# A change to a kernel

A Trainium2 kernel in raw Bass. Each change is traced through the code before it is run; then its result is given, and at the end why.

## The inputs

From the reference program:

~~~python
D_MODEL = 1024
BATCH = 1
SEQ = 256
DEPTH = 1
CHUNK = 64
N_LEFT_CHUNKS = 8
BAND = (N_LEFT_CHUNKS + 1) * CHUNK
ATT_HEADS = 8
HEAD_DIM = 64
ATT_WIDTH = ATT_HEADS * HEAD_DIM
MAX_REL = 128
SGU_BLOCK = 128
SGU_GROUPS = 8
SGU_WIDTH = 512
SGU_GROUP_DIM = SGU_WIDTH // SGU_GROUPS
IN_WIDTH = 3 * ATT_WIDTH + 2 * SGU_WIDTH
N_BRANCHES = 2
N_EXPERTS = 32
TOP_K = 4
D_EXPERT = D_MODEL
SWIGLU_LIMIT = 7.0
SWIGLU_ALPHA = 1.702
EXPERT_BLOCK = 256
N_MOD = 6
EPS = 1e-6
kernel_name = "hybrid_chunk_attn_gmlp_moe_block"
_drawn_inputs = setup_inputs
def setup_inputs(seed: int = 0) -> dict:
    key = jax.random.key(seed)
    ks = jax.random.split(key, 26)
    L, D = DEPTH, D_MODEL
    def nrm(k, shape, scale):
        return jax.random.normal(k, shape, jnp.float32) * scale
    return {
        "x": nrm(ks[0], (BATCH, SEQ, D), 1.0),
        "c": nrm(ks[1], (BATCH, D), 1.0),
        "w_ada": nrm(ks[2], (L, D, N_MOD * D), D ** -0.5),
        "b_ada": nrm(ks[3], (L, N_MOD * D), 0.02),
        "g_pre_mix": 1.0 + nrm(ks[4], (L, D), 0.05),
        "g_post_mix": 1.0 + nrm(ks[5], (L, D), 0.05),
        "w_in": nrm(ks[6], (L, D, IN_WIDTH), D ** -0.5),
        "rel_bias": nrm(ks[7], (L, ATT_HEADS, 2 * MAX_REL + 1), 0.5),
        "sgu_ln_g": 1.0 + nrm(ks[8], (L, SGU_WIDTH), 0.05),
        "sgu_ln_b": nrm(ks[9], (L, SGU_WIDTH), 0.02),
        "w_spatial": nrm(ks[10], (L, SGU_GROUPS, SGU_BLOCK, SGU_BLOCK), 0.5 * SGU_BLOCK ** -0.5),
        "b_spatial": 1.0 + nrm(ks[11], (L, SGU_GROUPS, SGU_BLOCK), 0.1),
        "w_branch_a": nrm(ks[12], (L, ATT_WIDTH, D), ATT_WIDTH ** -0.5),
        "w_branch_b": nrm(ks[13], (L, SGU_WIDTH, D), SGU_WIDTH ** -0.5),
        "w_gate": nrm(ks[14], (L, D, N_BRANCHES * D), D ** -0.5),
        "b_gate": nrm(ks[15], (L, N_BRANCHES * D), 0.02),
        "w_out": nrm(ks[16], (L, D, D), D ** -0.5),
        "g_pre_ffn": 1.0 + nrm(ks[17], (L, D), 0.05),
        "g_post_ffn": 1.0 + nrm(ks[18], (L, D), 0.05),
        "w_router": nrm(ks[19], (L, D, N_EXPERTS), D ** -0.5),
        "b_router": nrm(ks[20], (L, N_EXPERTS), 0.01),
        "w_gate_up": nrm(ks[21], (L, N_EXPERTS, D, 2 * D_EXPERT), D ** -0.5),
        "b_gate_up": nrm(ks[22], (L, N_EXPERTS, 2 * D_EXPERT), 0.02),
        "w_down": nrm(ks[23], (L, N_EXPERTS, D_EXPERT, D), D_EXPERT ** -0.5),
        "b_down": nrm(ks[24], (L, N_EXPERTS, D), 0.02),
    }
def setup_inputs(seed=0):
    import zlib
    import numpy as np
    out = dict(_drawn_inputs(seed))
    spreads = {}
    factors = {'b_gate': 4.127, 'b_gate_up': 6.096, 'b_down': 8.0, 'sgu_ln_g': 3.2, 'sgu_ln_b': 3.494}
    for name, (base, spread) in spreads.items():
        noise = np.random.default_rng([zlib.crc32(name.encode()), seed]).standard_normal(out[name].shape)
        drawn = base * np.exp(spread * noise) if base else spread * noise
        out[name] = __import__('jax').numpy.asarray(drawn.astype(out[name].dtype))
    for name, factor in factors.items():
        out[name] = (out[name] * factor).astype(out[name].dtype)
    return out
~~~

## The kernel

This version passes the check below. Parts that the changes do not touch are left out, as marked.

~~~python
from contextlib import ExitStack
import concourse.bass as bass
from concourse import mybir
ALU = mybir.AluOpType
ACT = mybir.ActivationFunctionType
F32 = mybir.dt.float32
I32 = mybir.dt.int32
BF16 = mybir.dt.bfloat16
AX = mybir.AxisListType
P = 128
TOK, D = 256, 1024
TT = TOK // P
KD = D // P
AW = 512
KA = AW // P
HEADS, HD = 8, 64
NREL = 257
GROUPS = 8
NMOD = 6
NEXP, TOPK = 32, 4
# ... lines 21 to 26 left out
LIMIT, ALPHA, EPS = 7.0, 1.702, 1e-6
# ... lines 28 to 30 left out
BW = 3 * P
# ... lines 32 to 42 stand in the diff
RUN = (NEXP - FIXED) // 4
# ... lines 44 to 46 left out
def page_of(name, part=0, half=0):
    return [n for n, pg in enumerate(PAGES) if pg[1:] == (name, part, half)][0]
def consumed(n):
# ... lines 50 to 61 stand in the diff
    with ExitStack() as ctx:
# ... lines 63 to 66 left out
        def sem(name):
            return ctx.enter_context(nc.semaphore(name))
        arena = sb("arena", [P, 11 * PAGE])
        def page(n, cols=PAGE):
            return arena[:, n * PAGE:n * PAGE + cols]
# ... lines 72 to 78 stand in the diff
        qT = part(at6, KA * TOK).rearrange("p (m t) -> p m t", m=KA)
        kT = part(at6 + 1024, KA * TOK).rearrange("p (m t) -> p m t", m=KA)
        v_sb = part(at6 + 2048, TT * AW).rearrange("p (t w) -> p t w", t=TT)
# ... lines 82 to 85 left out
        bias = part(at7, HEADS * TOK).rearrange("p (h k) -> p h k", h=HEADS)
        ybT = part(at7 + 2048, KA * TOK).rearrange("p (m t) -> p m t", m=KA)
        bsb = part(at7 + 3072, KA * P).rearrange("p (m t) -> p m t", m=KA)
        at8 = 8 * PAGE
        x_sb = part(at8, TT * D).rearrange("p (t d) -> p t d", t=TT)
        hT = part(at8 + 2048, KD * TOK).rearrange("p (k t) -> p k t", k=KD)
        mergedT = hT
        gates = part(at8 + 4096, 2 * KD * TOK).rearrange("p (m t) -> p m t", m=2 * KD)
        shift = part(at8 + 8192, D)
        scale = part(at8 + 9216, D)
        gain1 = part(at8 + 10240, D)
# ... lines 97 to 110 stand in the diff
        iota = sb("iota", [P, TOK])
        rank = sb("rank", [P, TT, NEXP])
        gate_tab = sb("gate_tab", [P, TT, NEXP])
# ... lines 114 to 119 stand in the diff
        pick = sb("pick", [96 + NBR, NBR, TB])
        work = sb("work", [P, 3200])
        prob = work[:, 0:2 * BW].rearrange("p (b k) -> p b k", b=2)
# ... lines 123 to 125 left out
        wr = work[:, 2176:2176 + KD * NEXP].rearrange("p (k e) -> p k e", k=KD)
        before = work[:, 2432:2432 + P]
        wr_shift = work[:, 2560:2560 + KD * NEXP].rearrange("p (k e) -> p k e", k=KD)
        scale_col = work[:, 2816:2816 + KD]
        shift_col = work[:, 2824:2824 + KD]
        squares = [work[:, 1664:2176], work[:, 2688:3200]]
        brow = work[0:HEADS, 0:BW]
# ... lines 133 to 146 left out
        small = sb("small", [P, 352])
        c_act = small[:, 0:8]
# ... lines 149 to 154 left out
        rstd = small[:, 60:68]
# ... lines 156 to 158 left out
        nmax = small[:, 88:92].rearrange("p (b s) -> p b s", b=2)
        psm = small[:, 92:96].rearrange("p (b s) -> p b s", b=2)
# ... lines 161 to 166 stand in the diff
        r1 = small[:, 344:352]
        wr_shift_sum = small[:, 296:328]
        expert_rank = small[0:NEXP, 136:137]
        UP, TOKS, TURN = (0, 1), 2, 3
        pp = psum("pp", [P, 4, 512])
        po = psum("po", [P, 4, 512])
        bias_rows = nc.dram_tensor("bias_rows", [HEADS, BW], F32)
# ... lines 174 to 181 stand in the diff
        s_gain = [sem(f"s_gain{i}") for i in range(4)]
        s_gspill, s_places, s_gback = sem("s_gspill"), sem("s_places"), sem("s_gback")
        s_const, s_pool, s_flip = sem("s_const"), sem("s_pool"), sem("s_flip")
# ... lines 185 to 191 stand in the diff
        s_score, s_soft, s_exp, s_prob = sem("s_score"), sem("s_soft"), sem("s_exp"), sem("s_prob")
        s_pT, s_pTev, s_pv, s_ya = sem("s_pT"), sem("s_pTev"), sem("s_pv"), sem("s_ya")
        s_br, s_mg, s_merged = sem("s_br"), sem("s_mg"), sem("s_merged")
        s_wo0 = sem("s_wo0")
        s_wo, s_sqh, s_ug = sem("s_wo"), sem("s_sqh"), sem("s_ug")
        s_x1, s_sqx, s_h2 = sem("s_x1"), sem("s_sqx"), sem("s_h2")
        s_hm, s_hr, s_r2, s_part, s_rms = sem("s_hm"), sem("s_hr"), sem("s_r2"), sem("s_part"), sem("s_rms")
        s_wr2, s_rconst = sem("s_wr2"), sem("s_rconst")
# ... lines 200 to 240 left out
        def page_k(n, k):
            cols = D if PAGES[n][1] in ("ada", "wo", "ba", "bb") else AW
            return page(n % RING)[:, k * cols:(k + 1) * cols]
        def page_landed(eng, n):
# ... lines 245 to 275 stand in the diff
                    sp.dma_start(bgu[bias_rows_of(slot, hh), :, :], bgu_v[e]).then_inc(s_bgu[slot], 16)
# ... lines 277 to 279 left out
            for n in range(len(PAGES)):
# ... lines 281 to 288 left out
                                     b_down[0][:, j * 512:(j + 1) * 512]).then_inc(s_bd, 16)
# ... lines 290 to 295 stand in the diff
                sp.dma_start(dlo_w[slot].rearrange("p (g r) d -> p g (r d)", r=2),
# ... lines 297 to 360 left out
        def _(pool):
# ... lines 362 to 377 left out
            for group in range(4):
                pool.wait_ge(s_const, 3 + group)
                rows = bias_rows_of(group // 2, group % 2)
                g.tensor_copy(pick[rows, :, :], ident[rows, rows].rearrange("r (i a) -> r i a", a=1).to_broadcast(
                    [NBR, NBR, TB])).then_inc(s_const, 1)
            pool.wait_ge(s_brow, 16)
            g.tensor_copy(brow[:, 0:P - 1], brow[:, P - 1:P].to_broadcast([HEADS, P - 1])).then_inc(s_bfill, 1)
            pool.wait_ge(s_bfill, 1)
            pool.dma_start(bias_rows[:, :], brow).then_inc(s_brows, 16)
# ... lines 387 to 407 stand in the diff
                                ALU.add).then_inc(s_merged, 1)
            pool.wait_ge(s_gspill, 16)
            g.memset(grids, -1.0).then_inc(s_pool, 1)
            pool.wait_ge(s_pool, 5)
            g.iota(key_add, pattern=[[-1, NEXP]], base=NEXP - 1, channel_multiplier=0,
                   allow_small_or_imprecise_dtypes=True).then_inc(s_pool, 1)
# ... lines 414 to 422 left out
            for t in range(TT):
                for half in range(2):
                    cols = slice(half * 512, half * 512 + 512)
                    pool.wait_ge(s_x1, 2 * t + half + 1)
                    g.tensor_tensor(h_sb[:, t, cols], x_sb[:, t, cols], scale[:, cols], ALU.mult).then_inc(s_hm, 1)
                for half in range(2):
                    cols = slice(half * 512, half * 512 + 512)
                    pool.wait_ge(s_hr, 2 * t + half + 1)
                    g.tensor_tensor(h_sb[:, t, cols], h_sb[:, t, cols], shift[:, cols], ALU.add).then_inc(s_h2, 1)
# ... lines 432 to 447 stand in the diff
                act.wait_ge(s_proj, bank + 1)
                a.activation(dst, pp[:, bank % 4, :], func, **kw).then_inc(s_projev, 1)
                bank += 1
# ... lines 451 to 463 stand in the diff
                evac(wsT[:, 4 * b:4 * b + 4, :].rearrange("p g t -> p (g t)"), ACT.Copy)
            for b in range(2):
# ... lines 466 to 484 stand in the diff
                act.wait_ge(s_soft, h + 1)
                a.activation(prob[:, h % 2, 0:P], prob[:, h % 2, 0:P], ACT.Exp, bias=nmax[:, h % 2, 0:1],
                             accum_out=psm[:, h % 2, 0:1])
                a.activation(prob[:, h % 2, P:BW], prob[:, h % 2, P:BW], ACT.Exp, bias=nmax[:, h % 2, 1:2],
# ... lines 489 to 494 stand in the diff
                        act.wait_ge(s_proj, bank + 1)
                    ins = a.activation(gates[:, m, :], pp[:, bank % 4, i * TOK:(i + 1) * TOK], ACT.Sigmoid,
                                       bias=bg_col[:, m:m + 1])
                ins.then_inc(s_projev, 1)
# ... lines 499 to 594 left out
        def _(dve):
            v = nc.vector
            chain = 0
            def link(ins):
                nonlocal chain
                chain += 1
# ... lines 601 to 664 stand in the diff
            dve.wait_ge(s_lnsq, 1)
            link(v.reciprocal(rstd[:, 2:4], rms[:, 2:4]))
            for t in range(TT):
                v.tensor_scalar(vv[:, t, :], vv[:, t, :], meanvar[:, t, 0:1], rstd[:, 2 + t:3 + t],
                                ALU.subtract, ALU.mult).then_inc(s_lnn, 1)
# ... lines 670 to 679 left out
            def normalise(h):
# ... lines 681 to 683 left out
                v.tensor_scalar(prob[:, h % 2, P:BW], prob[:, h % 2, P:BW], prc[:, h % 2, 1:2], None,
                                ALU.mult).then_inc(s_prob, 1)
            def heads_out(m):
# ... lines 687 to 701 stand in the diff
                dst = prob[:, 1, 0:TOK]
                link(v.tensor_tensor(dst.rearrange("p (b t) -> p b t", b=TT), src,
                                     bsb[:, m:m + 1, :].to_broadcast([P, TT, P]), ALU.add))
                v.tensor_tensor(ybT[:, m, :], ybT[:, m, :], dst, ALU.mult).then_inc(s_yb, 1)
                dve.wait_ge(s_yb, m + 1)
            for h in range(HEADS):
                if h + 1 < HEADS:
                    scores_bias(h + 1)
# ... lines 710 to 722 stand in the diff
                dve.wait_ge(s_sqh, 2 * t + half + 1)
                v.tensor_tensor(h_sb[:, t, cols], po[:, 2 * t + half, :], gain1[:, cols], ALU.mult).then_inc(s_ug, 1)
            def first_part(t, which, first, signal):
                dve.wait_ge(signal, 2 * t + 1)
                v.tensor_scalar(part_ms[:, 2 * which + t:2 * which + t + 1], ssq[:, first + 2 * t:first + 1 + 2 * t], EPS,
                                None, ALU.add).then_inc(s_part, 1)
# ... lines 729 to 747 left out
            def choose(t):
# ... lines 749 to 752 left out
                v.tensor_scalar(r1[:, t:t + 1], top8[:, t, 0:1], -1.0, None, ALU.mult).then_inc(s_ngm, 1)
                link(v.memset(top8[:, t, TOPK:8], FILLER))
# ... lines 755 to 761 stand in the diff
            weigh(0, 1)
# ... lines 763 to 867 left out
            for t in range(TT):
# ... lines 869 to 871 left out
                for half in range(2):
                    cols = slice(half * 512, half * 512 + 512)
                    v.scalar_tensor_tensor(out=y_out[:, t, cols], in0=y_out[:, t, cols], scalar=rstd[:, t:t + 1],
                                           in1=x1_back[:, t, cols], op0=ALU.mult, op1=ALU.add).then_inc(s_yo, 1)
        @block.tensor
# ... lines 877 to 901 stand in the diff
                if bank >= 4:
# ... lines 903 to 924 stand in the diff
                for b in range(2):
                    ps = next_bank()
# ... lines 927 to 932 stand in the diff
            def page_rows(name):
                pg = page_of(name)
                page_landed(pe, pg)
                for t in range(TT):
                    ps = next_bank()
                    for k in range(KD):
                        mm = t_.matmul(ps, hT[:, k, t * P:(t + 1) * P], page_k(pg, k), start=(k == 0),
                                       stop=(k == KD - 1))
                    mm.then_inc(s_proj, 1)
            page_T("q")
            pe.wait_ge(s_ws, 16)
            for b in range(2):
                ps = next_bank()
# ... lines 946 to 972 stand in the diff
                            g = 2 * m + r
                            col = (m % 2) * TOK + b * P
# ... lines 975 to 977 left out
                        mm.then_inc(s_sgu, 1)
# ... lines 979 to 986 stand in the diff
                t_.matmul(po[:, h % 2, P:BW], qT[r:r + HD, m, P:TOK], kT[r:r + HD, m, :], start=True,
# ... lines 988 to 990 left out
            def gate_group(n):
                pg = page_of("gate", n // 2)
# ... lines 993 to 1001 left out
            def branch(m, name, src):
                if m >= 4:
                    pe.wait_ge(s_mg, m - 3)
                else:
                    pe.wait_ge(s_projev, bank - 3 + m)
# ... lines 1007 to 1013 stand in the diff
            def values(h):
# ... lines 1015 to 1017 left out
                r, col = HD * (h % 2), 0
# ... lines 1019 to 1022 left out
                                   probT[:, (1 + b) * P:(2 + b) * P], start=(b == 0), stop=(b == 1))
                mm.then_inc(s_pv, 1)
# ... lines 1025 to 1030 stand in the diff
                    branch(0, "bb", ybT)
                    branch(1, "bb", ybT)
# ... lines 1033 to 1042 left out
            branch(2, "bb", ybT)
# ... lines 1044 to 1049 stand in the diff
                branch(m, "ba", yaT).then_inc(s_br, 1)
# ... lines 1051 to 1066 left out
            def route(t):
                for k in range(KD):
                    if k % 4 == 0:
                        pe.wait_ge(s_x1T, 2 * t + k // 4 + 1)
# ... lines 1071 to 1076 stand in the diff
                    mm = wo_part(0, half, k)
            mm.then_inc(s_wo, 1)
# ... lines 1079 to 1244 left out
~~~

## The check

Each version is built for the chip and then run in the instruction-level simulator with its race detector on. The run must end, and the outputs must be finite and agree with the reference within bounds. A version can fail by a data race, a semaphore race, a deadlock, NaN or inf, wrong values, a read of memory that it has not written, or a refusal by the build. The simulator fills memory that was never written with NaN and refuses most reads of bytes that still belong to an earlier tile.

## Change 1, to the kernel above

~~~diff
--- before.py
+++ after.py
@@ -32,11 +32,11 @@
 PAGE = 4096
 PAIR = 2 * P
 RING = 5
-PAGES = [("dve", "ada", 0, 0), ("dve", "ada", 0, 1), ("dve", "ada", 1, 0), ("dve", "ada", 1, 1)]
-PAGES += [("pe", "q", 0, 0)]
-for _n, _name in enumerate(("k", "v", "vv", "u")):
-    PAGES += [("pe", _name, 0, 0), ("dve", "ada", _n + 2, 0), ("dve", "ada", _n + 2, 1)]
-PAGES += [("pe", "gate", _n, 0) for _n in range(4)]
+PAGES = [("dve", "ada", 0, 0), ("col", "ada", 0, 1), ("dve", "ada", 1, 0), ("col", "ada", 1, 1)]
+PAGES += [("pe", "q", 0, 0), ("pe", "k", 0, 0), ("dve", "ada", 2, 0), ("pe", "v", 0, 0), ("dve", "ada", 2, 1)]
+PAGES += [("pe", "vv", 0, 0), ("dve", "ada", 3, 0), ("pe", "u", 0, 0), ("dve", "ada", 3, 1)]
+for _n in range(4):
+    PAGES += [("pe", "gate", _n, 0), ("dve", "ada", 4 + _n // 2, _n % 2)]
 PAGES += [("pe", "ba", 0, 0), ("pe", "bb", 0, 0), ("pe", "wo", 0, 0), ("pe", "wo", 1, 0)]
 IN_COL = {"q": 0, "k": AW, "v": 2 * AW, "u": 3 * AW, "vv": 4 * AW}
 FIXED = 4
@@ -50,12 +50,14 @@
     who, name, i, _ = PAGES[n]
     if who == "dve":
         return "dve_page", sum(1 for pg in PAGES[:n + 1] if pg[0] == "dve")
+    if who == "col":
+        return "col_page", sum(1 for pg in PAGES[:n + 1] if pg[0] == "col")
     if name in ("ba", "bb"):
         return "branch", KD
     if name == "wo":
         return "wo", TT + 1
-    turns = {"q": 0, "gate": 2 + 4}.get(name, 2)
-    return "proj", 8 + 2 * sum(1 for pg in PAGES[:n + 1] if pg[0] == "pe") + turns
+    turns = {"q": 0, "gate": 3 + i // 3}.get(name, 2)
+    return "proj", 4 + 2 * sum(1 for pg in PAGES[:n + 1] if pg[0] == "pe") + turns
 def block_program(nc, x, c, w_ada, b_ada, g_pre_mix, g_post_mix, w_in, rel_rev, sgu_ln_g, sgu_ln_b,
                   w_spatial, b_spatial, w_branch_a, w_branch_b, w_gate, b_gate, w_out, g_pre_ffn,
                   g_post_ffn, w_router, b_router, w_gate_up, b_gate_up, w_down, b_down, out):
@@ -72,7 +74,7 @@
         def part(start, cols):
             return arena[:, start:start + cols]
         at5 = 5 * PAGE
-        acc = part(at5, 2 * D).rearrange("p (b d) -> p b d", b=2)
+        x_hat = part(at5, TT * D).rearrange("p (t d) -> p t d", t=TT)
         vv = part(at5 + 2048, TT * AW).rearrange("p (t w) -> p t w", t=TT)
         ws = part(at5 + 3072, GROUPS * P).rearrange("p (g s) -> p g s", g=GROUPS)
         at6 = 6 * PAGE
@@ -97,14 +99,15 @@
         yaT = part(at8 + 11264, KA * TOK).rearrange("p (m t) -> p m t", m=KA)
         x1T = part(at8 + 11264, KD * P).rearrange("p (k t) -> p k t", k=KD)
         x_squares = part(at8 + 6144, D)
-        bm = part(at8 + 4096, D)[0:NMOD, :]
-        cb_rows = part(at8 + 5120, P)[0:KD + 2 * KD, :]
+        cb_rows = part(at8 + 5120, P)[0:5 * KD, :]
+        mod_rows = part(at8 + 5248, P)[0:2 * KD, :]
         gu_w = [part(b * 4 * PAGE, 4 * PAGE).rearrange("p (k s f) -> p k s f", k=KD, s=2) for b in range(2)]
         dlo_w = [page(9 - b).rearrange("p (k d) -> p k d", k=4) for b in range(2)]
         dhi_w = page(10).rearrange("p (k d) -> p k d", k=4)
         x1_back = page(0, TT * D).rearrange("p (t d) -> p t d", t=TT)
         y_out = page(1, TT * D).rearrange("p (t d) -> p t d", t=TT)
         h_sb = sb("h_sb", [P, TT, D])
+        acc = h_sb
         gain2 = sb("gain2", [P, D])
         ident = sb("ident", [P, P])
         ones = sb("ones", [P, P])
@@ -114,6 +117,7 @@
         tabs = sb("tabs", [NEXP, 3, NEXP], I32)
         nblk_i, wide_i, expert_i = tabs[:, 0, :], tabs[:, 1, :], tabs[:, 2, :]
         bgu = sb("bgu", [96 + NBR, 2, BR])
+        bm = [bgu[32 * h:32 * h + NMOD, :, :].rearrange("p s f -> p (s f)") for h in range(2)]
         grids = gain2[0:NEXP, 0:16 * NEXP].rearrange("p (n e) -> p n e", e=NEXP)
         key_add, place_rank, key, key_T, larger, at_place, at_place_T = [grids[:, n, :] for n in range(7)]
         values, picked, picked_cols = grids[:, 7:10, :], grids[:, 10:13, :], grids[:, 13:16, :]
@@ -161,6 +165,10 @@
         prc = small[:, 96:100].rearrange("p (b s) -> p b s", b=2)
         eps_col = small[:, 100:101]
         b_rt = small[:, 104:136]
+        mix_gain = small[:, 136:144]
+        ffn_gain = small[:, 144:152]
+        mix_scale = small[:, 152:160]
+        mix_shift = small[:, 160:168]
         logit = small[:, 136:208].rearrange("p (t e) -> p t e", t=TT)
         top8 = small[:, 208:224].rearrange("p (t e) -> p t e", t=TT)
         untaken = small[:, 224:296].rearrange("p (t e) -> p t e", t=TT)
@@ -174,8 +182,9 @@
         gain2_dram = nc.dram_tensor("gain2_dram", [1, D], F32)
         x1_dram = nc.dram_tensor("x1_dram", [P, TT, D], F32)
         s_page = [sem(f"s_page{i}") for i in range(RING)]
-        s_dve_page = sem("s_dve_page")
+        s_dve_page, s_col_page, s_split = sem("s_dve_page"), sem("s_col_page"), sem("s_split")
         s_x, s_c, s_ws, s_bm = sem("s_x"), sem("s_c"), sem("s_ws"), sem("s_bm")
+        s_modrows = sem("s_modrows")
         s_ln, s_bs, s_wr = sem("s_ln"), sem("s_bs"), sem("s_wr")
         s_brow, s_bfill, s_brows, s_bias, s_bmask = (sem("s_brow"), sem("s_bfill"), sem("s_brows"),
                                                      sem("s_bias"), sem("s_bmask"))
@@ -185,7 +194,8 @@
         s_cT, s_csig, s_cact = sem("s_cT"), sem("s_csig"), sem("s_cact")
         s_adasum, s_mod_a, s_mod_v = sem("s_adasum"), sem("s_mod_a"), sem("s_mod_v")
         s_wsm = sem("s_wsm")
-        s_ssx, s_scale, s_h = sem("s_ssx"), sem("s_scale"), sem("s_h")
+        s_ssx, s_xhat, s_xT = sem("s_ssx"), sem("s_xhat"), sem("s_xT")
+        s_mixcol, s_hTa, s_hTv = sem("s_mixcol"), sem("s_hTa"), sem("s_hTv")
         s_proj, s_projev = sem("s_proj"), sem("s_projev")
         s_mv, s_lnsq, s_lnn, s_lng, s_lnd = sem("s_mv"), sem("s_lnsq"), sem("s_lnn"), sem("s_lng"), sem("s_lnd")
         s_sgu, s_yb = sem("s_sgu"), sem("s_yb")
@@ -245,31 +255,32 @@
             eng.wait_ge(s_page[n % RING], 16 * (n // RING + 1))
         def page_free(eng, n):
             signal, count = consumed(n)
-            eng.wait_ge({"dve_page": s_dve_page, "branch": s_br, "wo": s_wo, "proj": s_proj}[signal], count)
+            eng.wait_ge({"dve_page": s_dve_page, "col_page": s_col_page, "branch": s_br, "wo": s_wo, "proj": s_proj}[signal], count)
+        def branch_bank(m):
+            return pp[:, (m + 2) % 4, :]
+        def xT_bank(k):
+            return po[:, k // 2, (k % 2) * TOK:(k % 2 + 1) * TOK]
         block = ctx.enter_context(nc.Block())
         @block.sync
         def _(sp):
             def small_loads(n):
                 if n == 0:
-                    sp.dma_start(brow[:, P - 1:BW], rel_rev[0]).then_inc(s_brow, 16)
-                    sp.dma_start(cb_rows[0:KD, :], c.rearrange("a (k p) -> (a k) p", p=P)).then_inc(s_c, 16)
-                    sp.dma_start(cb_rows[KD:3 * KD, :], b_gate.rearrange("a (k p) -> (a k) p", p=P)).then_inc(s_c, 16)
-                    sp.dma_start(bm, b_ada.rearrange("a (n d) -> (a n) d", d=D)).then_inc(s_bm, 16)
-                if n == 4:
                     sp.dma_start(x_sb, x_v).then_inc(s_x, 16)
-                    sp.dma_start(scale, g_pre_mix[0:1, :].to_broadcast([P, D])).then_inc(s_gain[0], 16)
                 if n == 6:
                     sp.dma_start(ws, w_spatial[0].rearrange("g t s -> t g s")).then_inc(s_ws, 16)
+                if n == 8:
                     sp.dma_start(gain1, g_post_mix[0:1, :].to_broadcast([P, D])).then_inc(s_gain[1], 16)
-                if n == 8:
-                    sp.dma_start(gain2[:], g_post_ffn[0:1, :].to_broadcast([P, D])).then_inc(s_gain[3], 16)
+                if n == 10:
                     sp.dma_start(ln_g, sgu_ln_g[0:1, :].to_broadcast([P, AW])).then_inc(s_ln, 16)
                     sp.dma_start(ln_b, sgu_ln_b[0:1, :].to_broadcast([P, AW])).then_inc(s_ln, 16)
-                    sp.dma_start(wr, w_router[0].rearrange("(k p) e -> p k e", p=P)).then_inc(s_wr, 16)
-                    sp.dma_start(b_rt, b_router[0:1, :].to_broadcast([P, NEXP])).then_inc(s_wr, 16)
                     for r in range(2):
                         sp.dma_start(bsb[HD * r:HD * r + HD, :, :],
                                      bs_v[r:r + 1].to_broadcast([HD, KA, P])).then_inc(s_bs, 16)
+                if n == 14:
+                    sp.dma_start(scale, g_pre_ffn[0:1, :].to_broadcast([P, D])).then_inc(s_gain[2], 16)
+                    sp.dma_start(gain2[:], g_post_ffn[0:1, :].to_broadcast([P, D])).then_inc(s_gain[3], 16)
+                    sp.dma_start(wr, w_router[0].rearrange("(k p) e -> p k e", p=P)).then_inc(s_wr, 16)
+                    sp.dma_start(b_rt, b_router[0:1, :].to_broadcast([P, NEXP])).then_inc(s_wr, 16)
             bs_v = b_spatial[0].rearrange("(m r) t -> r m t", r=2)
             def load_bgu(slot, e):
                 for hh in range(2):
@@ -290,6 +301,12 @@
                 if n >= RING:
                     page_free(sp, n - RING)
                 src = page_src(n)
+                if n == 3:
+                    sp.dma_start(page(n)[:, 0:2 * D].rearrange("p (k n) -> p k n", k=2),
+                                 src[:, 0:2, :]).then_inc(s_split, 16)
+                    sp.dma_start(page(n)[:, 2 * D:4 * D].rearrange("p (k n) -> p k n", k=2),
+                                 src[:, 2:4, :]).then_inc(s_page[n], 16)
+                    continue
                 sp.dma_start(page(n % RING).rearrange("p (k n) -> p k n", k=src.shape[1]),
                              src).then_inc(s_page[n % RING], 16)
             def load_dlo(slot, e):
@@ -387,21 +404,19 @@
             pool.wait_ge(s_brows, 16)
             window = bass.AP(bias_rows, 0, [[1, P], [BW, HEADS], [1, TOK]])
             pool.dma_start(bias_up, window).then_inc(s_bias, 16)
-            pool.wait_ge(s_h, TT)
-            pool.dma_start(scale, g_pre_ffn[0:1, :].to_broadcast([P, D])).then_inc(s_gain[2], 16)
-            pool.wait_ge(s_projev, 12)
+            pool.wait_ge(s_projev, 8)
             g.affine_select(out=wsT, in_=wsT, compare_op=ALU.is_ge, fill=0.0, base=0,
                             pattern=[[0, GROUPS], [1, P]], channel_multiplier=-1).then_inc(s_wsm, 1)
             pool.wait_ge(s_projev, 4)
             g.memset(bias[0:HD, :, TOK - HD:TOK], NEG).then_inc(s_bmask, 1)
-            pool.wait_ge(s_mod_v, 3)
-            pool.dma_start(gain2_dram[:, :], gain2[0:1, :]).then_inc(s_gspill, 16)
             for t in range(TT):
                 pool.wait_ge(s_lnn, t + 1)
                 pool.wait_ge(s_ln, 32)
                 g.tensor_tensor(vv[:, t, :], vv[:, t, :], ln_g, ALU.mult).then_inc(s_lng, 1)
                 pool.wait_ge(s_lng, t + 1)
                 g.tensor_tensor(vv[:, t, :], vv[:, t, :], ln_b, ALU.add).then_inc(s_lnd, 1)
+            pool.wait_ge(s_mod_v, 3)
+            pool.dma_start(gain2_dram[:, :], gain2[0:1, :]).then_inc(s_gspill, 16)
             for m in range(KD):
                 pool.wait_ge(s_mg, m + 1)
                 g.tensor_tensor(mergedT[:, m, :], gates[:, m, :], gates[:, KD + m, :],
@@ -432,16 +447,22 @@
         @block.scalar
         def _(act):
             a = nc.scalar
+            for n, rows in enumerate((c, b_gate[:, 0:D], b_gate[:, D:2 * D], g_pre_mix, g_pre_ffn)):
+                act.dma_start(cb_rows[n * KD:(n + 1) * KD, :],
+                              rows.rearrange("a (k p) -> (a k) p", p=P)).then_inc(s_c, 16)
+            act.dma_start(brow[:, P - 1:BW], rel_rev[0]).then_inc(s_brow, 16)
+            act.dma_start(mod_rows, b_ada[:, 0:2 * D].rearrange("a (k p) -> (a k) p", p=P)).then_inc(s_modrows, 16)
+            for half in range(2):
+                act.dma_start(bm[half], b_ada.rearrange("a (n h d) -> h (a n) d", h=2, d=512)[half]).then_inc(s_bm, 16)
             act.wait_ge(s_cact, 1)
             a.activation(c_sig, c_col, ACT.Sigmoid).then_inc(s_csig, 1)
+            a.preload_act_table(ACT.Sqrt)
             act.wait_ge(s_x, 16)
             for t in range(TT):
                 a.activation(x_squares, x_sb[:, t, :], ACT.Square, accum_out=ssq[:, t:t + 1]).then_inc(s_act, 1)
                 act.wait_ge(s_act, t + 1)
             act.wait_ge(s_pool, 3)
             a.activation(rms[:, 0:2], ssq[:, 0:2], ACT.Sqrt, scale=1.0 / D, bias=eps_col).then_inc(s_ssx, 1)
-            act.wait_ge(s_adasum, 1)
-            a.copy(shift, po[:, 2:4, :].rearrange("p b n -> p (b n)")).then_inc(s_mod_a, 1)
             bank = 0
             def evac(dst, func, n_banks=1, **kw):
                 nonlocal bank
@@ -451,13 +472,12 @@
             def heads(buf, b):
                 return buf[:, 2 * b:2 * b + 2, :].rearrange("p m t -> p (m t)")
             for b in range(4):
+                if b == 3:
+                    act.wait_ge(s_mixcol, 1)
+                    for k in range(KD // 2):
+                        a.activation(hT[:, k, :], xT_bank(k), ACT.Identity, scale=mix_scale[:, k:k + 1],
+                                     bias=mix_shift[:, k:k + 1]).then_inc(s_hTa, 1)
                 evac(bias[:, 2 * b:2 * b + 2, :].rearrange("p h k -> p (h k)"), ACT.Copy)
-            for t in range(TT):
-                for q in range(2):
-                    act.wait_ge(s_proj, bank + 1)
-                    a.copy(hT[:, 4 * q:4 * q + 4, t * P:(t + 1) * P],
-                           pp[:, bank % 4, :].rearrange("p (k t) -> p k t", k=4)).then_inc(s_projev, 1)
-                    bank += 1
             for b in range(2):
                 evac(heads(qT, b), ACT.Copy, scale=float(HD) ** -0.5)
             for b in range(2):
@@ -466,19 +486,18 @@
                 evac(heads(kT, b), ACT.Copy)
             for t in range(TT):
                 evac(v_sb[:, t, :], ACT.Copy)
-            act.wait_ge(s_adasum, 4)
-            act.wait_ge(s_h, TT)
-            a.copy(shift, po[:, 0:2, :].rearrange("p b n -> p (b n)")).then_inc(s_mod_a, 1)
+            def evac_col(col):
+                nonlocal bank
+                act.wait_ge(s_proj, bank + 1)
+                a.copy(col, pp[:, bank % 4, 0:KD]).then_inc(s_projev, 1)
+                bank += 1
             for t in range(TT):
                 evac(vv[:, t, :], ACT.Gelu)
             for b in range(2):
                 evac(heads(ybT, b), ACT.Gelu)
-            for col in (scale_col, shift_col):
-                for q in range(2):
-                    act.wait_ge(s_proj, bank + 1)
-                    a.copy(col[:, 4 * q:4 * q + 4],
-                           pp[:, bank % 4, :].rearrange("p (k t) -> p k t", k=4)[:, :, 0]).then_inc(s_projev, 1)
-                    bank += 1
+            evac_col(shift_col)
+            act.wait_ge(s_adasum, 4)
+            a.copy(shift, po[:, 0:2, :].rearrange("p b n -> p (b n)")).then_inc(s_mod_a, 1)
             act.wait_ge(s_mv, TT)
             a.activation(rms[:, 2:4], meanvar[:, :, 1], ACT.Sqrt, bias=eps_col).then_inc(s_lnsq, 1)
             def softmax_exp(h):
@@ -489,6 +508,8 @@
                              accum_out=psm[:, h % 2, 1:2]).then_inc(s_exp, 1)
             softmax_exp(0)
             for h in range(HEADS):
+                if h == 6:
+                    evac_col(scale_col)
                 for i in range(2):
                     m = 2 * h + i
                     if i == 0:
@@ -601,64 +622,64 @@
                 ins.then_inc(s_dve, 1)
                 dve.wait_ge(s_dve, chain)
             dve.wait_ge(s_cT, 1)
+            v.tensor_copy(mix_gain, pp[:, 0, 3 * KD:4 * KD])
+            v.tensor_copy(ffn_gain, pp[:, 0, 4 * KD:5 * KD])
             v.tensor_copy(cb_col, pp[:, 0, 0:3 * KD]).then_inc(s_cact, 1)
             dve.wait_ge(s_csig, 1)
             v.tensor_tensor(c_act, c_col, c_sig, ALU.mult).then_inc(s_cact, 1)
             dve.wait_ge(s_cact, 2)
-            dve.wait_ge(s_bm, 16)
+            def page_sum(n, half, ks):
+                pg = page_of("ada", n, half)
+                page_landed(dve, pg)
+                for k in ks:
+                    kk = 4 * half + k
+                    if kk == 0:
+                        link(v.tensor_scalar(acc[:, n % 2, :], page_k(pg, k), c_act[:, kk:kk + 1], None, ALU.mult))
+                        for h in range(2 if n >= 2 else 0):
+                            rows, cols = slice(32 * h, 32 * h + NMOD), slice(512 * h, 512 * h + 512)
+                            ins = v.scalar_tensor_tensor(out=acc[rows, n % 2, cols], in0=bm[h],
+                                                         scalar=ident[rows, 32 * h + n:32 * h + n + 1],
+                                                         in1=acc[rows, n % 2, cols], op0=ALU.mult, op1=ALU.add)
+                        if n >= 2:
+                            link(ins)
+                        continue
+                    ins = v.scalar_tensor_tensor(out=acc[:, n % 2, :], in0=page_k(pg, k), scalar=c_act[:, kk:kk + 1],
+                                                 in1=acc[:, n % 2, :], op0=ALU.mult, op1=ALU.add)
+                    if k < 3:
+                        link(ins)
+                    else:
+                        ins.then_inc(s_dve_page, 1)
+                        dve.wait_ge(s_dve_page, consumed(pg)[1])
             def modulation(n):
-                if n >= 2:
-                    dve.wait_ge(s_adasum, n - 1)
+                dve.wait_ge(s_bm, 32)
+                dve.wait_ge(s_adasum, n - 1)
                 for half in range(2):
-                    pg = page_of("ada", n, half)
-                    page_landed(dve, pg)
-                    for k in range(4):
-                        kk = 4 * half + k
-                        if kk == 0:
-                            link(v.tensor_scalar(acc[:, n % 2, :], page_k(pg, k), c_act[:, kk:kk + 1], None, ALU.mult))
-                            link(v.scalar_tensor_tensor(out=acc[0:NMOD, n % 2, :], in0=bm, scalar=ident[0:NMOD, n:n + 1],
-                                                        in1=acc[0:NMOD, n % 2, :], op0=ALU.mult, op1=ALU.add))
-                            continue
-                        ins = v.scalar_tensor_tensor(out=acc[:, n % 2, :], in0=page_k(pg, k), scalar=c_act[:, kk:kk + 1],
-                                                     in1=acc[:, n % 2, :], op0=ALU.mult, op1=ALU.add)
-                        if k < 3:
-                            link(ins)
-                        else:
-                            ins.then_inc(s_dve_page, 1)
-                            dve.wait_ge(s_dve_page, 2 * n + half + 1)
+                    page_sum(n, half, range(4))
             def mod_bank(n):
                 return po[:, 2:4, :] if n % 2 == 0 else po[:, 0:2, :]
             def flat2(ap):
                 return ap.rearrange("p b n -> p (b n)")
-            modulation(0)
-            modulation(1)
             dve.wait_ge(s_ssx, 1)
             link(v.reciprocal(rstd[:, 0:2], rms[:, 0:2]))
-            dve.wait_ge(s_adasum, 2)
-            dve.wait_ge(s_gain[0], 16)
-            v.scalar_tensor_tensor(out=scale, in0=flat2(mod_bank(1)), scalar=1.0, in1=scale,
-                                   op0=ALU.add, op1=ALU.mult).then_inc(s_scale, 1)
-            dve.wait_ge(s_scale, 1)
-            dve.wait_ge(s_mod_a, 1)
-            for t in range(TT):
-                link(v.scalar_tensor_tensor(out=h_sb[:, t, :], in0=x_sb[:, t, :], scalar=rstd[:, t:t + 1], in1=scale,
-                                            op0=ALU.mult, op1=ALU.mult))
-                v.tensor_tensor(h_sb[:, t, :], h_sb[:, t, :], shift, ALU.add).then_inc(s_h, 1)
+            for t in range(TT):
+                v.tensor_scalar(x_hat[:, t, :], x_sb[:, t, :], rstd[:, t:t + 1], None, ALU.mult).then_inc(s_xhat, 1)
+            page_sum(0, 0, range(4))
+            page_sum(1, 0, range(4))
+            dve.wait_ge(s_col_page, 2)
+            v.scalar_tensor_tensor(out=mix_scale, in0=pp[:, 3, KD:2 * KD], scalar=1.0, in1=mix_gain,
+                                   op0=ALU.add, op1=ALU.mult)
+            v.tensor_copy(mix_shift, pp[:, 3, 0:KD]).then_inc(s_mixcol, 1)
+            dve.wait_ge(s_mixcol, 1)
+            dve.wait_ge(s_xT, 1)
+            for k in range(KD // 2, KD):
+                v.tensor_scalar(hT[:, k, :], xT_bank(k), mix_scale[:, k:k + 1], mix_shift[:, k:k + 1],
+                                ALU.mult, ALU.add).then_inc(s_hTv, 1)
             modulation(2)
             dve.wait_ge(s_adasum, 3)
             dve.wait_ge(s_gain[1], 16)
             v.tensor_tensor(gain1, gain1, flat2(mod_bank(2)), ALU.mult).then_inc(s_mod_v, 1)
             modulation(3)
-            modulation(4)
-            dve.wait_ge(s_adasum, 5)
-            dve.wait_ge(s_gain[2], 16)
-            v.scalar_tensor_tensor(out=scale, in0=flat2(mod_bank(4)), scalar=1.0, in1=scale,
-                                   op0=ALU.add, op1=ALU.mult).then_inc(s_mod_v, 1)
-            modulation(5)
-            dve.wait_ge(s_adasum, 6)
-            dve.wait_ge(s_gain[3], 16)
-            v.tensor_tensor(gain2[:], gain2[:], flat2(mod_bank(5)), ALU.mult).then_inc(s_mod_v, 1)
-            dve.wait_ge(s_projev, 18)
+            dve.wait_ge(s_projev, 14)
             for t in range(TT):
                 link(v.bn_stats(stats[:, t, :], vv[:, t, :]))
                 v.bn_aggr(meanvar[:, t, :], stats[:, t, :]).then_inc(s_mv, 1)
@@ -687,15 +708,8 @@
                 dve.wait_ge(s_pv, 2 * m + 2)
                 v.tensor_copy(yaT[:, m, :], po[:, 3, 0:TOK]).then_inc(s_ya, 1)
             scores_bias(0)
-            dve.wait_ge(s_wr, 32)
-            dve.wait_ge(s_projev, 24)
-            def over_experts(col):
-                return col.rearrange("p (k a) -> p k a", a=1).to_broadcast([P, KD, NEXP])
-            link(v.tensor_tensor(wr_shift, wr, over_experts(shift_col), ALU.mult))
-            v.tensor_reduce(wr_shift_sum, wr_shift.rearrange("p k e -> p e k"), AX.X, ALU.add)
-            v.tensor_tensor(wr, wr, over_experts(scale_col), ALU.mult).then_inc(s_wr2, 1)
             dve.wait_ge(s_bs, 32)
-            dve.wait_ge(s_projev, 20)
+            dve.wait_ge(s_projev, 16)
             for m in range(KA):
                 dve.wait_ge(s_sgu, m // 2 + 1)
                 src = po[:, 2 + m // 2, (m % 2) * TOK:(m % 2 + 1) * TOK].rearrange("p (b t) -> p b t", b=TT)
@@ -710,13 +724,32 @@
                 normalise(h)
                 if h >= 2 and h % 2 == 0:
                     heads_out(h // 2 - 1)
+                n, half = 4 + h // 4, h // 2 % 2
+                if h % 4 == 0:
+                    dve.wait_ge(s_adasum, n - 1)
+                page_sum(n, half, range(2 * (h % 2), 2 * (h % 2) + 2))
             heads_out(KA - 1)
+            dve.wait_ge(s_wr, 32)
+            dve.wait_ge(s_projev, 24)
+            link(v.scalar_tensor_tensor(out=scale_col, in0=scale_col, scalar=1.0, in1=ffn_gain, op0=ALU.add, op1=ALU.mult))
+            def over_experts(col):
+                return col.rearrange("p (k a) -> p k a", a=1).to_broadcast([P, KD, NEXP])
+            link(v.tensor_tensor(wr_shift, wr, over_experts(shift_col), ALU.mult))
+            v.tensor_reduce(wr_shift_sum, wr_shift.rearrange("p k e -> p e k"), AX.X, ALU.add)
+            v.tensor_tensor(wr, wr, over_experts(scale_col), ALU.mult).then_inc(s_wr2, 1)
+            dve.wait_ge(s_adasum, 5)
+            dve.wait_ge(s_gain[2], 16)
+            v.scalar_tensor_tensor(out=scale, in0=flat2(mod_bank(4)), scalar=1.0, in1=scale,
+                                   op0=ALU.add, op1=ALU.mult).then_inc(s_mod_v, 1)
+            dve.wait_ge(s_adasum, 6)
+            dve.wait_ge(s_gain[3], 16)
+            v.tensor_tensor(gain2[:], gain2[:], flat2(mod_bank(5)), ALU.mult).then_inc(s_mod_v, 1)
             v.memset(y_sb, 0.0).then_inc(s_zero, 1)
             v.memset(selgT, 0.0).then_inc(s_zero, 1)
             for m in range(KD):
                 dve.wait_ge(s_br, m + 1)
-                v.tensor_tensor(gates[:, m, :], pp[:, m % 4, 0:TOK], gates[:, m, :], ALU.mult)
-                v.tensor_tensor(gates[:, KD + m, :], pp[:, m % 4, TOK:2 * TOK], gates[:, KD + m, :],
+                v.tensor_tensor(gates[:, m, :], branch_bank(m)[:, 0:TOK], gates[:, m, :], ALU.mult)
+                v.tensor_tensor(gates[:, KD + m, :], branch_bank(m)[:, TOK:2 * TOK], gates[:, KD + m, :],
                                 ALU.mult).then_inc(s_mg, 1)
             def weigh(t, half):
                 cols = slice(half * 512, half * 512 + 512)
@@ -755,7 +788,7 @@
                 link(v.match_replace(untaken[:, t, :], top8[:, t, :], logit[:, t, :], TAKEN))
                 v.tensor_tensor(chosen[:, t, :], untaken[:, t, 0:NEXP], logit[:, t, 0:NEXP],
                                 ALU.not_equal).then_inc(s_chosen, 1)
-            dve.wait_ge(s_mod_a, 2)
+            dve.wait_ge(s_mod_a, 1)
             v.memset(logit[:, :, NEXP:NEXP + 8 - TOPK], FILLER)
             weigh(0, 0)
             first_part(0, 0, 2, s_sqh)
@@ -877,25 +910,8 @@
         def _(pe):
             t_ = nc.tensor
             pe.wait_ge(s_const, 1)
-            pe.wait_ge(s_c, 32)
-            t_.transpose(pp[:, 0, 0:3 * KD], cb_rows, ident[0:3 * KD, 0:3 * KD]).then_inc(s_cT, 1)
-            def modulation_sum(n):
-                if n == 0:
-                    pe.wait_ge(s_pool, 2)
-                elif n == 2:
-                    pe.wait_ge(s_mod_a, 1)
-                elif n == 3:
-                    pe.wait_ge(s_scale, 1)
-                elif n == 4:
-                    pe.wait_ge(s_mod_v, 1)
-                elif n == 5:
-                    pe.wait_ge(s_mod_a, 2)
-                pe.wait_ge(s_dve_page, 2 * n + 2)
-                for half in range(2):
-                    mm = t_.matmul(po[:, 2 * (1 - n % 2) + half, :], ones[:], acc[:, n % 2, half * 512:(half + 1) * 512],
-                                   start=True, stop=True)
-                mm.then_inc(s_adasum, 1)
-            modulation_sum(0)
+            pe.wait_ge(s_c, 80)
+            t_.transpose(pp[:, 0, 0:5 * KD], cb_rows, ident[0:5 * KD, 0:5 * KD]).then_inc(s_cT, 1)
             bank = 0
             def next_bank():
                 nonlocal bank
@@ -903,22 +919,60 @@
                     pe.wait_ge(s_projev, bank - 3)
                 bank += 1
                 return pp[:, (bank - 1) % 4, :]
-            pe.wait_ge(s_cact, 1)
-            pe.wait_ge(s_flip, 1)
-            pe.wait_ge(s_bias, 16)
-            for b in range(4):
+            def column_sums(n, at, stop=False):
+                for j in range(KD):
+                    mm = t_.matmul(at[:, j:j + 1], acc[:, n % 2, j * P:(j + 1) * P], ones[:, 0:1], start=False,
+                                   stop=stop and j == KD - 1, skip_group_check=True)
+                return mm
+            def column_products(n, ks, stop=False):
+                pg = page_of("ada", n, 1)
+                for k in ks:
+                    for j in range(KD):
+                        mm = t_.matmul(pp[:, 3, n * KD + j:n * KD + j + 1], page_k(pg, k)[:, j * P:(j + 1) * P],
+                                       c_act[:, 4 + k:5 + k], start=False,
+                                       stop=stop and (k, j) == (3, KD - 1), skip_group_check=True)
+                return mm
+            def flip_heads(b):
+                pe.wait_ge(s_flip, 1)
+                pe.wait_ge(s_bias, 16)
                 t_.matmul(next_bank(), flip, bias_up[:, 2 * b:2 * b + 2, :].rearrange("p h k -> p (h k)"), start=True,
                           stop=True).then_inc(s_proj, 1)
-            modulation_sum(1)
-            for t in range(TT):
-                pe.wait_ge(s_h, t + 1)
-                for q in range(2):
-                    ps = next_bank()
-                    for i in range(4):
-                        mm = t_.transpose(ps[:, i * P:(i + 1) * P], h_sb[:, t, (4 * q + i) * P:(4 * q + i + 1) * P],
-                                          ident[:])
-                    mm.then_inc(s_proj, 1)
-            pe.wait_ge(s_projev, 8)
+            pe.wait_ge(s_modrows, 16)
+            t_.matmul(pp[:, 3, 0:2 * KD], mod_rows, ident[0:2 * KD, 0:2 * KD], start=True, stop=False,
+                      skip_group_check=True)
+            for t in range(TT):
+                pe.wait_ge(s_xhat, t + 1)
+                for k in range(KD):
+                    mm = t_.transpose(xT_bank(k)[:, t * P:(t + 1) * P], x_hat[:, t, k * P:(k + 1) * P], ident[:])
+            mm.then_inc(s_xT, 1)
+            pe.wait_ge(s_pool, 2)
+            pe.wait_ge(s_cact, 2)
+            page_landed(pe, page_of("ada", 0, 1))
+            column_products(0, range(4)).then_inc(s_col_page, 1)
+            pe.wait_ge(s_dve_page, 1)
+            column_sums(0, pp[:, 3, 0:KD]).then_inc(s_adasum, 1)
+            for b in range(3):
+                flip_heads(b)
+            pe.wait_ge(s_split, 16)
+            column_products(1, range(2))
+            pe.wait_ge(s_dve_page, 2)
+            column_sums(1, pp[:, 3, KD:2 * KD]).then_inc(s_adasum, 1)
+            page_landed(pe, page_of("ada", 1, 1))
+            column_products(1, range(2, 4), stop=True).then_inc(s_col_page, 1)
+            pe.wait_ge(s_mixcol, 1)
+            flip_heads(3)
+            def modulation_sum(n):
+                pe.wait_ge(s_dve_page, 2 * n)
+                for half in range(2):
+                    mm = t_.matmul(po[:, 2 * (1 - n % 2) + half, :], ones[:], acc[:, n % 2, half * 512:(half + 1) * 512],
+                                   start=True, stop=True)
+                mm.then_inc(s_adasum, 1)
+            def modulation_column(n):
+                pe.wait_ge(s_dve_page, 2 * n)
+                ps = next_bank()
+                for j in range(KD):
+                    mm = t_.matmul(ps[:, j:j + 1], acc[:, n % 2, j * P:(j + 1) * P], ones[:, 0:1], start=True, stop=True)
+                mm.then_inc(s_proj, 1)
             def page_T(name):
                 pg = page_of(name)
                 page_landed(pe, pg)
@@ -927,6 +981,8 @@
                     for i in range(2):
                         m = 2 * b + i
                         for k in range(KD):
+                            if name == "q" and m == 0:
+                                pe.wait_ge(s_hTa if k < KD // 2 else s_hTv, k % (KD // 2) + 1)
                             mm = t_.matmul(ps[:, i * TOK:(i + 1) * TOK], page_k(pg, k)[:, m * P:(m + 1) * P],
                                            hT[:, k, :], start=(k == 0), stop=(k == KD - 1))
                     mm.then_inc(s_proj, 1)
@@ -946,27 +1002,17 @@
                 for i in range(4):
                     mm = t_.transpose(ps[:, i * P:(i + 1) * P], ws[:, 4 * b + i, :], ident[:])
                 mm.then_inc(s_proj, 1)
-            modulation_sum(2)
             page_T("k")
             page_rows("v")
+            modulation_sum(2)
+            page_rows("vv")
+            page_T("u")
+            modulation_column(3)
             modulation_sum(3)
-            page_rows("vv")
-            modulation_sum(4)
-            page_T("u")
-            modulation_sum(5)
-            pe.wait_ge(s_mod_v, 2)
-            pe.wait_ge(s_mod_a, 2)
-            for rows in (scale, shift):
-                for q in range(2):
-                    ps = next_bank()
-                    for i in range(4):
-                        mm = t_.transpose(ps[:, i * P:(i + 1) * P], rows[:, (4 * q + i) * P:(4 * q + i + 1) * P],
-                                          ident[:])
-                    mm.then_inc(s_proj, 1)
             def spatial():
                 pe.wait_ge(s_lnd, TT)
                 pe.wait_ge(s_wsm, 1)
-                pe.wait_ge(s_mod_v, 2)
+                pe.wait_ge(s_mod_v, 1)
                 for m in range(KA):
                     for r in range(2):
                         for b in range(TT):
@@ -979,8 +1025,8 @@
             def scores(h):
                 m, r = h // 2, HD * (h % 2)
                 if h == 0:
-                    pe.wait_ge(s_projev, 14)
-                    pe.wait_ge(s_mod_v, 3)
+                    pe.wait_ge(s_projev, 10)
+                    pe.wait_ge(s_mod_a, 1)
                 if h >= 2:
                     pe.wait_ge(s_soft, h - 1)
                 t_.matmul(po[:, h % 2, 0:P], qT[r:r + HD, m, 0:P], kT[r:r + HD, m, 0:P], start=True, stop=True)
@@ -1007,7 +1053,7 @@
                 page_landed(pe, page_of(name))
                 half = ("ba", "bb").index(name)
                 for k in range(KA):
-                    mm = t_.matmul(pp[:, m % 4, half * TOK:(half + 1) * TOK],
+                    mm = t_.matmul(branch_bank(m)[:, half * TOK:(half + 1) * TOK],
                                    page_k(page_of(name), k)[:, m * P:(m + 1) * P], src[:, k, :], start=(k == 0),
                                    stop=(k == KA - 1))
                 return mm
@@ -1025,6 +1071,8 @@
             gate_group(0)
             spatial()
             for h in range(HEADS):
+                if h == 5:
+                    modulation_column(4)
                 if h + 1 < HEADS:
                     gate_group(h + 1)
                 else:
@@ -1044,6 +1092,9 @@
             values(HEADS - 1)
             branch(3, "bb", ybT)
             pe.wait_ge(s_ya, KA)
+            modulation_sum(4)
+            pe.wait_ge(s_soft, HEADS)
+            modulation_sum(5)
             for m in range(KD):
                 if m >= 4:
                     branch(m, "bb", ybT)
@@ -1071,6 +1122,7 @@
                     mm = t_.matmul(pp[:, 2 + t, 0:NEXP], x1T[:, k, :], wr[:, k, :], start=(k == 0),
                                    stop=(k == KD - 1), skip_group_check=True)
                 mm.then_inc(s_lg, 1)
+            pe.wait_ge(s_mod_v, 3)
             for k in range(KD):
                 pe.wait_ge(s_merged, k + 1)
                 for half in range(2):
~~~

### Trace

1. Hunks in order.
- `PAGES` and `consumed`: two pages get owner "col", and the order and proj counts change.
- Arena: `x_hat` takes `acc`'s old place, `acc = h_sb`, `cb_rows` grows to 40 rows, `mod_rows` is new, and `bm` becomes two views of `bgu`.
- `small`: four 8-column names at 136 to 168, under `logit`.
- Semaphores: `s_col_page`, `s_split`, `s_modrows`, `s_xhat`, `s_xT`, `s_mixcol`, `s_hTa`, `s_hTv`. `s_scale` and `s_h` go.
- SP: small loads move, and page 3 is split in two.
- Pool: waits become 8 and 4, and the gain2 spill moves after LayerNorm.
- ACT: six kinds of small load, `hT` from `po`, `evac_col`.
- DVE: `page_sum`, `mix_scale`, adaLN sums 4 and 5 inside the head loop, `branch_bank`.
- PE: columns in pp bank 3, transposes in `po`, modulation columns, sums 4 and 5 late.

2. Page counts. Order: 0 ada0, 1 col, 2 ada1, 3 col, 4 q, 5 k, 6 ada2, 7 v, 8 ada2, 9 vv, 10 ada3, 11 u, 12 ada3, 13 gate0, 14 ada4, 15 gate1, 16 ada4, 17 gate2, 18 ada5, 19 gate3, 20 ada5, 21 ba, 22 bb, 23 and 24 wo. PE increments `s_proj`: flips 1-4, q 5-6, ws 7-8, k 9-10, v 11-12, vv 13-14, u 15-16, column 3 at 17, gate groups 0-5 at 18-23 (one bank per group, as the ACT loop evacuates them), column 4 at 24, groups 6-7 at 25-26. `consumed` gives q 6, k 10, v 12, vv 14, u 16, gates 19, 21, 23, 4+18+4=26. All agree.

3. Evacuation order. ACT: bias 4, q 6, wsT 8, k 10, v 12, vv 14, ybT 16, shift column 17, gates 18-23. `if h == 6: evac_col(scale_col)` is 24, then 25 and 26. Waits of 8, 4, 14, 16, 24 and 10 match their data.

4. Branch banks. `bank` is 26 at the first branch, so `bank - 3 + m` = 23+m frees index 22+m, which is bank (m+2)%4. `branch_bank` is the same expression. For m>=4, `s_mg` at m-3 covers the reader four back. Closed.

5. Is bank 3 of `pp` safe as an accumulator? `mod_rows.T @ ident[0:16,0:16]` with start=True writes columns 0-15. Every later product and sum has start=False. The Trainium skill's PSUM page states that such writes accumulate where the bits are set, and no other start falls in bank 3 before `pe.wait_ge(s_mixcol, 1)` precedes `flip_heads(3)`. DVE reads after `s_col_page` 2, the last matmul, and matmuls complete in order. Column n*8+j gets bias, four k chunks from products and four from `acc`: the full sum. Only the last column carries stop; `skip_group_check=True` is on all of them.

6. Bank 0: DVE copies columns 24-40 and 0-24, the last with `s_cact`. PE waits `s_cact` 2 before the flips. The five rows' loads total 80, matching `s_c, 80`. Each name maps correctly: c, two gate halves, mix gain, ffn gain.

7. `hT`. Transposes fill `po`: k=0-3 in banks 0-1 for ACT, 4-7 in banks 2-3 for DVE, so no shared bank. ACT has no `s_xT` wait. Is that a race? `s_mixcol` follows `s_col_page` 2, which PE raises after the transposes, so it is ordered. q waits `s_hTa` or `s_hTv` 1 to 4 per k, and later pages follow on PE. The value is x·rstd·(1+scale)·gain + shift, as before.

8. Page 3 halves: products k=0,1 wait `s_split`, k=2,3 wait `s_page[3]` at 16. Page 8 waits for `s_col_page` 2 and then reaches 32. No mixed increments.

9. `acc` reuse. `s_adasum` runs: columns 0,1 give 1,2; sums 2 to 5 give 3 to 6. Page sum n waits n-1: n=2 waits 1, n=3 waits 2, n=4 at h=0 waits 3, n=5 at h=4 waits 4. Column 3 precedes sum 3, so 4 covers both readers; column 4 reads slot 0 after `s_dve_page` 8, and n=5 uses slot 1. `weigh` writes `h_sb` only after DVE has waited for 6.

10. Bias rows. `bm[h]` starts at partition 32h, as do `acc[rows]` and `ident[rows, 32h+n]`, so all inputs share a quadrant. The identity selects row n once per half. The two halves are disjoint and the link follows both. The width needs 2*BR = 512; BR is in left-out lines.

11. `po` reuse. Sum 2 writes banks 2-3 after q waited for `s_hTv`; sum 3 writes 0-1 after `s_hTa`. `spatial` waits `s_mod_v` 1 (gain1 has read 2-3) and `scores` waits `s_mod_a` 1 (shift copied). Sum 4 follows `s_ya` 4; sum 5 follows `s_soft` 8. `wo_part` comes after `s_mod_v` 3. All readers covered.

12. Deadlock? Page 18 waits for proj 19, and 19 for dve page 7 (DVE h=1). Gate group 6 at PE h=5 needs page 19, met. Column 4 needs dve page 8, raised at DVE h=3, whose scores PE issued earlier. Page 16 waits proj 16 and 20 waits proj 21, both earlier than their readers. Page 22 waits proj 23. DVE raises `s_ya` 4 before waiting `s_adasum` 5, and PE waits for it before sum 4. The pool's wait for `s_mod_v` 3 now follows the LayerNorm that `spatial` needs, avoiding a cycle. None found.

13. `small` overlap: `ffn_gain` is last read by the linked `scale_col` update, before DVE's `logit` memset. ACT's reads of the mix columns end before q. The late router scale is (1+mod)·gain, equal to the old transposed row.

14. Remaining memory questions. `bgu` is now `bm` until page sum (5,0) at h=4; the SP lines that first call `load_bgu` are left out, so their order against that read cannot be tested. `bias_up`'s place is left out too, and flip 3 reads it while `hT` is being written. Neither gives a printed fault.

15. Weighing. Printed counts, banks and cross-engine waits all close. The riskiest printed access is the shared accumulator in pp bank 3, closed by `dve.wait_ge(s_col_page, 2)` and `pe.wait_ge(s_mixcol, 1)`. The residual risk is a race on `bgu` or `bias_up` through unseen lines. The forecast is that the version passes.

Verdict before the run: it passes the check (chance of passing: 73 in 100).

### Result

The version passed the check. It also gave the right result on a Trainium2 chip.

## Why change 1 passed

A near version failed with a data race:

~~~text
PsumBankConflict: PSUM bank conflict (core 0): PE WRITE(pp) and the earlier Activation READ(pp) both use PSUM bank 0, partitions 0-31, and nothing orders them: the earlier instruction is Activation instruction #71 and engine PE is only synchronized with Activation instructions through #68.
Prior Instruction I-565 : ACT Activation out=[dt.float32@arena_set+40192:[[45056, 128], [1, 256]]] in=[dt.float32@pp_set+256:[[2048, 128], [1, 256]], dt.float32@small_set+37:[[352, 128], [1, 1]], 1, 0] func=ActivationFunctionType.Sigmoid  update:S[s_projev]++1
[cut]
~~~

From that version to this one:

~~~diff
--- before.py
+++ after.py
@@ -257,4 +257,6 @@
             signal, count = consumed(n)
             eng.wait_ge({"dve_page": s_dve_page, "col_page": s_col_page, "branch": s_br, "wo": s_wo, "proj": s_proj}[signal], count)
+        def branch_bank(m):
+            return pp[:, (m + 2) % 4, :]
         def xT_bank(k):
             return po[:, k // 2, (k % 2) * TOK:(k % 2 + 1) * TOK]
@@ -747,6 +749,6 @@
             for m in range(KD):
                 dve.wait_ge(s_br, m + 1)
-                v.tensor_tensor(gates[:, m, :], pp[:, m % 4, 0:TOK], gates[:, m, :], ALU.mult)
-                v.tensor_tensor(gates[:, KD + m, :], pp[:, m % 4, TOK:2 * TOK], gates[:, KD + m, :],
+                v.tensor_tensor(gates[:, m, :], branch_bank(m)[:, 0:TOK], gates[:, m, :], ALU.mult)
+                v.tensor_tensor(gates[:, KD + m, :], branch_bank(m)[:, TOK:2 * TOK], gates[:, KD + m, :],
                                 ALU.mult).then_inc(s_mg, 1)
             def weigh(t, half):
@@ -1052,5 +1054,5 @@
                 half = ("ba", "bb").index(name)
                 for k in range(KA):
-                    mm = t_.matmul(pp[:, m % 4, half * TOK:(half + 1) * TOK],
+                    mm = t_.matmul(branch_bank(m)[:, half * TOK:(half + 1) * TOK],
                                    page_k(page_of(name), k)[:, m * P:(m + 1) * P], src[:, k, :], start=(k == 0),
                                    stop=(k == KA - 1))
~~~

The place most easily broken is the hand-over of `pp` from gate evacuations to branch matmuls. Recounted, `next_bank()` is called 26 times: flips 4, q 2, ws 2, k 2, v 2, vv 2, u 2, shift column 1, gate groups 8, scale column 1. For m below 4, `pe.wait_ge(s_projev, bank - 3 + m)` waits for 23+m, which frees turn 22+m (turns counted from 0), in bank (m+2)%4. `branch_bank(m)` returns exactly that bank, for the matmuls and for DVE's reads. From m=4, `pe.wait_ge(s_mg, m - 3)` covers the reader four turns back.

The near version wrote `pp[:, m % 4, ...]`. Branch 0 then wrote bank 0 after waiting for 23, while bank 0's last user, turn 24, needs 25. The message names that pair: PE WRITE(pp) against an Activation READ at `pp_set+256`, bank 0. The output offset 40192 is gates row 13, the second half of gate group 6, which is turn 24.

In the kernel before the change the total was 32, so the wait 29+m freed turn 28+m, in bank m%4, and the old index was right. The rule that one bank must not be accessed by two unordered engines comes from the message and the PSUM page of the Trainium skill. This version's pass and its right chip result are both reported; no chip run of the near version is reported.

The trace in hindsight. The forecast was right. Step 4 decided it: 26 turns, wait 23+m, turn 22+m, bank (m+2)%4, all recounted from `next_bank()`; steps 2 and 3 supply the counts it needs, and they agree with `consumed`. Step 13 is false in "ACT's reads of the mix columns end before q": q's first matmul waits only for `s_hTa` 1, so ACT's reads for k=1 to 3 may still be pending then. Steps 10 and 14 rested on left-out lines: BR, the first `load_bgu` and the place of `bias_up`. The pass settles for the checker that no race or bad shape arises there. The trace named no second fault.

To carry over. When a change alters how many turns a rotating PSUM buffer takes, recompute the total modulo the bank count, and check that code indexing the banks by its own counter lands on the bank its wait frees.
